# A change to a kernel

A Trainium2 kernel in Tile. Each change is traced through the code before it is run; then its result is given, and at the end why.

## The inputs

From the reference program:

~~~python
D_MODEL = 1024
BATCH = 1
SEQ = 512
DEPTH = 2
GRID_W = 64
CTX_LEN = 256
N_MIXERS = 2
N_MOD = 6
EPS = 1e-6
D_RNN = 1280
RG_BLOCKS = 10
RG_BLOCK_W = D_RNN // RG_BLOCKS
CONV_W = 4
CONV_PAD_L = 2
CONV_PAD_R = CONV_W - 1 - CONV_PAD_L
RG_C = 8.0
RG_A_MIN = 0.9
RG_A_MAX = 0.999
ML_HEADS = 8
ML_DQK = D_MODEL // (2 * ML_HEADS)
ML_DV = D_MODEL // ML_HEADS
ML_CHUNK = 64
ML_QK_W = ML_HEADS * ML_DQK
ML_V_W = ML_HEADS * ML_DV
ML_IN_W = 2 * ML_QK_W + ML_V_W + D_MODEL + 4 * ML_HEADS
ML_FGATE_BIAS_LO = 3.0
ML_FGATE_BIAS_HI = 6.0
N_GROUPS = 4
EXPERTS_PER_GROUP = 8
N_EXPERTS = N_GROUPS * EXPERTS_PER_GROUP
TOP_K = 2
D_EXPERT = 512
MOE_BLOCK = 128
kernel_name = 'bidir_rglru_mlstm_hier_moe_prefix_dit'
~~~

The reference program's inputs, by name, type and shape:

~~~text
x: float32 [1, 512, 1024]
c: float32 [1, 1024]
ctx: float32 [1, 256, 1024]
c_ctx: float32 [1024]
l0_ada_w: float32 [1024, 6144]
l0_ada_b: float32 [6144]
l0_norm1_g: float32 [1024]
l0_norm2_g: float32 [1024]
l0_rg_w_in: float32 [1024, 2560]
l0_rg_conv_w: float32 [4, 1280]
l0_rg_conv_b: float32 [1280]
l0_rg_w_a: float32 [2, 10, 128, 128]
l0_rg_b_a: float32 [2, 1280]
l0_rg_w_x: float32 [2, 10, 128, 128]
l0_rg_b_x: float32 [2, 1280]
l0_rg_lambda: float32 [2, 1280]
l0_rg_w_out: float32 [1280, 1024]
l0_moe_w_grp: float32 [1024, 4]
l0_moe_b_grp: float32 [4]
l0_moe_w_exp: float32 [1024, 32]
l0_moe_b_exp: float32 [32]
l0_moe_w_gate: float32 [32, 1024, 512]
l0_moe_w_up: float32 [32, 1024, 512]
l0_moe_w_down: float32 [32, 512, 1024]
l1_ada_w: float32 [1024, 6144]
l1_ada_b: float32 [6144]
l1_norm1_g: float32 [1024]
l1_norm2_g: float32 [1024]
l1_ml_w_in: float32 [1024, 3104]
l1_ml_b_gates: float32 [32]
l1_ml_norm_g: float32 [1024]
l1_ml_w_out: float32 [1024, 1024]
l1_moe_w_grp: float32 [1024, 4]
l1_moe_b_grp: float32 [4]
l1_moe_w_exp: float32 [1024, 32]
l1_moe_b_exp: float32 [32]
l1_moe_w_gate: float32 [32, 1024, 512]
l1_moe_w_up: float32 [32, 1024, 512]
l1_moe_w_down: float32 [32, 512, 1024]
final_norm_g: float32 [1024]
~~~

## The kernel

This version passes the check below. Parts that the changes do not touch are left out, as marked.

~~~python
from contextlib import ExitStack
import concourse.bass as bass
import concourse.tile as tile
from concourse import mybir
F32 = mybir.dt.float32
F32R = mybir.dt.float32r
BF = mybir.dt.bfloat16
I32 = mybir.dt.int32
AF = mybir.ActivationFunctionType
OP = mybir.AluOpType
AX = mybir.AxisListType
PSUM = bass.MemoryType.PSUM
ET = mybir.EngineType
P = 128
D = 1024
KD = D // P
SEQ = 512
CTX = 256
NTOK = SEQ + CTX
NT0 = NTOK // P
# ... lines 21 to 26 left out
NE = 32
NG = 4
EG = 8
F = 512
CAP = 64
NPAIR = NE // 2
BIG = 1.0e30
class Net:
# ... lines 35 to 40 left out
    def consts(self, ctx):
        tc, nc = self.tc, self.nc
        cp = ctx.enter_context(tc.tile_pool(name="consts", bufs=1))
# ... lines 44 to 50 left out
        self.before = cp.tile([P, P], BF, name="before")
        nc.vector.tensor_scalar(self.before, jp, 0.0, None, op0=OP.is_gt)
# ... lines 53 to 62 left out
        self.iota64 = cp.tile([P, P], F32, name="iota64")
        nc.gpsimd.iota(self.iota64.rearrange("p (a b) -> p a b", a=2), pattern=[[0, 2], [1, 64]], base=0,
                       channel_multiplier=0, allow_small_or_imprecise_dtypes=True)
        self.iotat = cp.tile([P, NTOK], F32, name="iotat")
        nc.gpsimd.iota(self.iotat, pattern=[[1, NTOK]], base=1, channel_multiplier=0,
                       allow_small_or_imprecise_dtypes=True)
# ... lines 69 to 71 left out
    def ada_cond(self):
# ... lines 73 to 75 left out
        with tc.tile_pool(name="cond", bufs=1) as p, tc.tile_pool(name="condp", bufs=1, space=PSUM) as pp:
# ... lines 77 to 81 left out
            pt = pp.tile([P, 16], F32, name="pt")
# ... lines 83 to 91 left out
        ps = psum.tile([P, 512], F32, name="pg")
# ... lines 93 to 100 left out
        ps2 = psum.tile([P, 512], F32, name="pg")
# ... lines 102 to 130 left out
    def norm_T(self, l, xt, hhi, hlo, lat_perm, psum, work):
# ... lines 132 to 139 left out
        for k in range(KD):
            pt = psum.tile([P, 2, 512], F32, name="pa")
# ... lines 142 to 158 left out
    def rg_small(self, l=0):
# ... lines 160 to 163 left out
        with tc.tile_pool(name="sv", bufs=1) as p, tc.tile_pool(name="svp", bufs=1, space=PSUM) as pp:
# ... lines 165 to 172 left out
            pt = pp.tile([P, 126], F32, name="ptsv")
# ... lines 174 to 198 left out
    def rg_mixer(self, ctx_y):
        tc, nc, A = self.tc, self.nc, self.A
        self.y = ctx_y.tile([P, NB, NTOK], F32, name="yrg")
        with ExitStack() as st:
            hp = st.enter_context(tc.tile_pool(name="h0", bufs=1))
            wsp = st.enter_context(tc.tile_pool(name="ws", bufs=3))
            hhi = hp.tile([P, KD, NTOK], F32R, name="hhi")
            hlo = hp.tile([P, KD, NTOK], F32R, name="hlo")
            pa = st.enter_context(tc.tile_pool(name="pa", bufs=2, space=PSUM))
            pb = st.enter_context(tc.tile_pool(name="pb", bufs=2, space=PSUM))
            with tc.tile_pool(name="n0", bufs=1) as wk:
# ... lines 210 to 213 left out
                nxt = self.ada_load(0, 0, wsp), self.ada_load(0, 1, wsp)
                for n in range(8):
                    w, nxt = nxt[0], nxt[1:]
                    if n + 2 < 8:
                        nxt = nxt + (self.ada_load(0, n + 2, wsp),)
# ... lines 219 to 221 left out
            with tc.tile_pool(name="m0", bufs=2) as wk, tc.tile_pool(name="m1", bufs=1) as w1:
                def load(c0):
                    w = wsp.tile([P, KD, 256], F32, name="ws")
                    nc.sync.dma_start(w, A["l0_rg_w_in"][:, c0:c0 + 256].rearrange("(k p) f -> p k f", p=P))
                    return w
                def proj(wt, c):
                    hi = wk.tile([P, KD, P], F32R, name="whi")
                    lo = wk.tile([P, KD, P], F32R, name="wlo")
# ... lines 230 to 238 left out
                def stage_a(s, w):
                    for c in range(2):
# ... lines 241 to 250 left out
                        for o, i, n in ((0, 0, CTX), (CTX, 258, SEQ)):
                            nc.scalar.activation(u[:, o:o + n], up[:, i:i + n], AF.Identity,
                                                 scale=self.cw[:, 0, b:b + 1], bias=self.cb[:, b:b + 1])
# ... lines 254 to 257 left out
                def stage_b(s, wg):
                    q4, a4, i4 = [], [], []
                    for c in range(2):
# ... lines 261 to 263 left out
                            ps = pb.tile([P, 1024], F32, name="pg")
# ... lines 265 to 267 left out
                        for d in range(2):
                            v = d * NB + b
                            ps = gate(2 * d)
                            tr = wk.tile([P, NTOK], F32, name="tr")
# ... lines 272 to 288 left out
                    for q in q4:
                        nc.scalar.activation(q, q, AF.Sqrt, scale=-0.25)
                    for q, a, i, d in zip(q4, a4, i4, (0, 1, 0, 1)):
                        nc.vector.tensor_mul(q, q, i)
                        if d == 0:
                            nc.vector.tensor_tensor_scan(i, a, q, 0.0, op0=OP.mult, op1=OP.add)
                        else:
                            nc.vector.tensor_tensor_scan(i[:, 0:CTX][:, ::-1], a[:, 0:CTX][:, ::-1],
                                                         q[:, 0:CTX][:, ::-1], 0.0, op0=OP.mult, op1=OP.add)
                            nc.vector.tensor_tensor_scan(i[:, CTX:NTOK][:, ::-1], a[:, CTX:NTOK][:, ::-1],
                                                         q[:, CTX:NTOK][:, ::-1], i[:, 0:1], op0=OP.mult, op1=OP.add)
# ... lines 300 to 315 left out
                wu = load(DR)
                ada_w = []
                wg = {}
                for s in range(NS + 1):
# ... lines 320 to 323 left out
                    if s >= 1:
                        wc = load(256 * (s - 1))
                    if s + 1 < NS:
                        wu = load(DR + 256 * (s + 1))
# ... lines 328 to 332 left out
    def rg_out(self, x):
# ... lines 334 to 336 left out
        with tc.tile_pool(name="ro", bufs=1) as w1, tc.tile_pool(name="ro2", bufs=2) as wk, \
                tc.tile_pool(name="rop", bufs=4, space=PSUM) as pp:
            wo = w1.tile([P, NB, D], F32, name="wo")
# ... lines 340 to 342 left out
            gt = w1.tile([P, 2, D], F32, name="gt1")
            for i in range(2):
                self.mod_bcast(gt[:, i, :], 0, 0, i)
            for t in range(NT0):
                for h in range(2):
# ... lines 348 to 351 left out
                    tmp = wk.tile([P, 512], F32, name="tmp")
                    g = gt[:, 1 if t < 2 else 0, h * 512:(h + 1) * 512]
                    nc.vector.tensor_mul(tmp, ps, g)
                    xs = x[:, t, h * 512:(h + 1) * 512]
                    nc.vector.tensor_add(xs, xs, tmp)
    def moe_prep(self, l, x, NT, rt):
        tc, nc, A = self.tc, self.nc, self.A
        off = NT0 - NT
        hd = self.hd[l]
        lg = rt.tile([P, NT, 36], F32, name="lg")
        with ExitStack() as st:
            w1 = st.enter_context(tc.tile_pool(name="mp1", bufs=1))
            wk = st.enter_context(tc.tile_pool(name="mp2", bufs=2))
            pp = st.enter_context(tc.tile_pool(name="mpp", bufs=2, space=PSUM))
            z = w1.tile([1, D], F32, name="zrow")
            nc.vector.memset(z, 0.0)
            nc.sync.dma_start(hd[0:1, :], z)
            wr = w1.tile([P, KD, 36], F32, name="wr")
# ... lines 370 to 376 left out
            g2 = w1.tile([P, len(conds), D], F32, name="g2b")
            sh = w1.tile([P, len(conds), D], F32, name="sh2b")
# ... lines 379 to 381 left out
            for t in range(NT):
                i = 1 if l == 0 and t < 2 else 0
                xs = x[:, off + t, :]
                h = wk.tile([P, D], F32, name="h2")
                ss = wk.tile([P, 1], F32, name="ss2")
                nc.scalar.activation(h, xs, AF.Square, accum_out=ss)
                self.rstd(ss, 1, D)
                nc.vector.scalar_tensor_tensor(h, xs, ss, g2[:, i, :], op0=OP.mult, op1=OP.mult)
                nc.vector.tensor_add(h, h, sh[:, i, :])
                nc.sync.dma_start(hd[1 + t * P:1 + (t + 1) * P, :], h)
                hT = wk.tile([P, KD, P], F32, name="h2T")
                for a in range(2):
                    pt = pp.tile([P, 4, P], F32, name="pt")
                    for k in range(4):
                        nc.tensor.transpose(pt[:, k, :], h[:, (4 * a + k) * P:(4 * a + k + 1) * P], self.ident)
                    nc.scalar.activation(hT[:, 4 * a:4 * a + 4, :], pt, AF.Copy)
                pl = pp.tile([P, 36], F32, name="pl")
                for k in range(KD):
                    nc.tensor.matmul(pl, hT[:, k, :], wr[:, k, :], start=k == 0, stop=k == KD - 1)
                nc.vector.tensor_add(lg[:, t, :], pl, rb)
            def bc(a, *shape):
                return a.to_broadcast([P, NT] + list(shape))
# ... lines 404 to 407 left out
            V.tensor_reduce(m.rearrange("p t o -> p (t o)"), gl, AX.X, OP.max)
# ... lines 409 to 412 left out
            V.tensor_reduce(psel.rearrange("p t o -> p (t o)"), eg, AX.X, OP.add)
            V.reciprocal(psel, psel)
            pos = w1.tile([P, NE], F32, name="pos")
            nc.gpsimd.iota(pos, pattern=[[1, NE]], base=0, channel_multiplier=0,
                           allow_small_or_imprecise_dtypes=True)
            def first(vals, n, oh, mx, tag):
                V.tensor_reduce(mx.rearrange("p t o -> p (t o)"), vals, AX.X, OP.max)
                V.tensor_tensor(oh, vals, bc(mx, n), OP.is_lt)
                pn = pos[:, 0:n].unsqueeze(1).to_broadcast([P, NT, n])
                V.scalar_tensor_tensor(oh, oh, 64.0, pn, op0=OP.mult, op1=OP.add)
                mi = w1.tile([P, NT, 1], F32, name="mi" + tag)
                V.tensor_reduce(mi.rearrange("p t o -> p (t o)"), oh, AX.X, OP.min)
                V.tensor_tensor(oh, pn, bc(mi, n), OP.is_equal)
            og = w1.tile([P, NT, NG], F32, name="og")
            first(gl, NG, og, m, "g")
            V.tensor_scalar(og, og, 1.0, BIG, op0=OP.subtract, op1=OP.mult)
            e1 = w1.tile([P, NT, NE], F32, name="e1")
            V.tensor_add(e1.rearrange("p t (g e) -> p t g e", e=EG), el.rearrange("p t (g e) -> p t g e", e=EG),
                         og.unsqueeze(3).to_broadcast([P, NT, NG, EG]))
            m1 = w1.tile([P, NT, 1], F32, name="m1")
            o1 = w1.tile([P, NT, NE], F32, name="o1")
            first(e1, NE, o1, m1, "a")
            V.scalar_tensor_tensor(e1, o1, -BIG, e1, op0=OP.mult, op1=OP.add)
            m2 = w1.tile([P, NT, 1], F32, name="m2")
            o2 = w1.tile([P, NT, NE], F32, name="o2")
            first(e1, NE, o2, m2, "b")
            V.tensor_sub(m2, m2, m1)
            nc.scalar.activation(m2, m2, AF.Exp)
            V.tensor_scalar(m1, m2, 1.0, None, op0=OP.add)
            V.reciprocal(m1, m1)
            V.tensor_mul(m1, m1, psel)
            V.tensor_mul(m2, m2, m1)
            wt = w1.tile([P, NT, NE], F32, name="wt")
            V.tensor_mul(wt, o1, bc(m1, NE))
            V.tensor_mul(e1, o2, bc(m2, NE))
            V.tensor_add(wt, wt, e1)
            asg = w1.tile([P, NT, NE], BF, name="asg")
            V.tensor_add(asg, o1, o2)
            cum = w1.tile([P, NT, NE], BF, name="cum")
            V.memset(cum[:, 0, :], 0.0)
            for t in range(1, NT):
                V.tensor_add(cum[:, t, :], cum[:, t - 1, :], asg[:, t - 1, :])
            tot = w1.tile([P, NE], BF, name="tot")
            V.tensor_add(tot, cum[:, NT - 1, :], asg[:, NT - 1, :])
            pr = pp.tile([P, NT, NE], F32, name="pt")
            nc.tensor.matmul(pr, self.before, asg, start=True, stop=False)
# ... lines 459 to 466 stand in the diff
            V.tensor_scalar(self.rk, self.rk, -1.0, None, op0=OP.add)
            self.tb = rt.tile([P, NT, 2], BF, name="tb")
            for t in range(NT):
                nc.gpsimd.memset(self.tb[:, t, 0:1], float(P * t))
            V.tensor_scalar(self.tb[:, :, 1:2], self.pidx.unsqueeze(1).to_broadcast([P, NT, 1]), 1.0, None, op0=OP.add)
            self.wp = rt.tile([P, NT, NE, 3], BF, name="wp")
            for j in range(3):
# ... lines 474 to 520 stand in the diff
        V = nc.vector
        with ExitStack() as st:
            rt = st.enter_context(tc.tile_pool(name="rt", bufs=1))
            pieces = {}
            def piece(name, e, h):
                w = wring.tile([P, 4, F], F32, name="wring")
                if name == "down":
                    w = w.rearrange("p a b -> p (a b)").rearrange("p (j d) -> p j d", j=2)
                    src = A[f"l{l}_moe_w_down"][e, h * 256:(h + 1) * 256, :].rearrange("(p j) d -> p j d", j=2)
                else:
                    src = A[f"l{l}_moe_w_{name}"][e, h * 512:(h + 1) * 512, :].rearrange("(p j) f -> p j f", j=4)
                nc.sync.dma_start(w, src)
                pieces[name, e, h] = w
            order = []
            for p in range(NPAIR):
                for h in range(2):
                    for n in ("gate", "up"):
                        for i in range(2):
                            order.append((n, 2 * p + i, h))
                for h in range(2):
                    for i in range(2):
                        order.append(("down", 2 * p + i, h))
            self.moe_prep(l, x, NT, rt)
            wk = st.enter_context(tc.tile_pool(name="mw", bufs=2))
            w1 = st.enter_context(tc.tile_pool(name="mw1", bufs=1))
            pgu = st.enter_context(tc.tile_pool(name="pgu", bufs=1, space=PSUM))
            pdn = st.enter_context(tc.tile_pool(name="pdn", bufs=1, space=PSUM))
            ptr = st.enter_context(tc.tile_pool(name="ptr", bufs=2, space=PSUM))
            psc = st.enter_context(tc.tile_pool(name="psc", bufs=2, space=PSUM))
            conds = (0, 1) if l == 0 else (0,)
# ... lines 551 to 587 stand in the diff
                    for n, ps in (("gate", pg), ("up", pu)):
                        for j in range(4):
                            for i in range(2):
# ... lines 591 to 621 stand in the diff
                    for n, ps in (("gate", pg), ("up", pu)):
                        for j in range(4):
                            for i in range(2):
# ... lines 625 to 636 stand in the diff
                        for i in range(2):
# ... lines 638 to 664 stand in the diff
        W = A["l1_ml_w_in"]
        self.qT = sp.tile([P, 4, SEQ], F32, name="qT")
        self.kT = sp.tile([P, 4, SEQ], F32, name="kT")
        self.kt = sp.tile([P, NT0, 512], F32, name="kt")
        self.v1 = sp.tile([P, NT0, 8, 129], F32, name="v1")
        self.og = sp.tile([P, 4, D], F32, name="og")
        self.li = sp.tile([64, NTOK], F32, name="li")
        self.lf = sp.tile([64, NTOK], F32, name="lf")
        nc.gpsimd.memset(self.v1[:, :, :, 128:129], 1.0)
        with ExitStack() as st:
            hp = st.enter_context(tc.tile_pool(name="h1", bufs=1))
            wsp = st.enter_context(tc.tile_pool(name="ws1", bufs=2))
            hhi = hp.tile([P, KD, NTOK], F32R, name="hhi")
            hlo = hp.tile([P, KD, NTOK], F32R, name="hlo")
            pa = st.enter_context(tc.tile_pool(name="pa1", bufs=2, space=PSUM))
            pb = st.enter_context(tc.tile_pool(name="pb1", bufs=2, space=PSUM))
            with tc.tile_pool(name="n1", bufs=1) as wk:
                self.norm_T(1, x, hhi, hlo, True, pa, wk)
            with tc.tile_pool(name="i1", bufs=2) as wk, tc.tile_pool(name="i2", bufs=1) as w1:
                ng = w1.tile([P, D], F32, name="ng")
                g = A["l1_ml_norm_g"]
                nc.sync.dma_start(ng, bass.AP(tensor=g.tensor, offset=g.offset, ap=[[0, P], [1, D]]))
                def load(c0, n):
                    w = wsp.tile([P, KD, n], F32, name="ws")
                    nc.sync.dma_start(w, W[:, c0:c0 + n].rearrange("(k p) f -> p k f", p=P))
                    return w
                def split(w, n=256):
                    parts = []
                    for a in range(2):
                        hi = wk.tile([P, 4, n], F32R, name="whi", bufs=3)
                        lo = wk.tile([P, 4, n], F32R, name="wlo", bufs=3)
                        self.split(hi, lo, w[:, 4 * a:4 * a + 4, :], nc.gpsimd)
                        parts.append((hi, lo))
                    return parts
                def chan(ps, parts, c, t0, t1):
                    for k in range(KD):
                        hi, lo = parts[k // 4]
                        for j, (w, h) in enumerate(((hi, hhi), (hi, hlo), (lo, hhi))):
                            nc.tensor.matmul(ps, w[:, k % 4, c * P:(c + 1) * P], h[:, k, t0:t1],
                                             start=k == 0 and j == 0, stop=k == KD - 1 and j == 2)
                def toks(ps, parts, t):
                    for k in range(KD):
                        hi, lo = parts[k // 4]
                        for j, (w, h) in enumerate(((hi, hhi), (hi, hlo), (lo, hhi))):
                            nc.tensor.matmul(ps, h[:, k, t * P:(t + 1) * P], w[:, k % 4, :],
                                             start=k == 0 and j == 0, stop=k == KD - 1 and j == 2)
                wg0 = w1.tile([P, KD, 32], F32, name="wg0")
# ... lines 712 to 717 left out
                wgp = wsp.tile([P, KD, 4, 32], F32, name="ws")
# ... lines 719 to 722 left out
                chan(ps[:, 1, :], parts, 0, CTX, NTOK)
                chan(ps[:, 0, 256:512], parts, 0, 0, CTX)
# ... lines 725 to 729 left out
                for i in range(12):
                    parts = split(load(256 * i, 256))
                    if i < 4:
                        for c in range(2):
                            blk = 2 * (i % 2) + c
                            ps = pa.tile([P, 512], F32, name="pa")
                            chan(ps, parts, c, CTX, NTOK)
                            if i < 2:
                                nc.scalar.activation(self.qT[:, blk, :], ps, AF.Copy, scale=0.125)
                            else:
                                nc.scalar.activation(self.kT[:, blk, :], ps, AF.Copy)
                        if i >= 2:
                            for t in range(2):
                                ps = pa.tile([P, 512], F32, name="pa")
                                toks(ps[:, 0:256], parts, t)
                                nc.scalar.activation(self.kt[:, t, 256 * (i - 2):256 * (i - 1)], ps[:, 0:256], AF.Copy)
                    elif i < 8:
                        for t in range(NT0):
# ... lines 748 to 750 left out
                            nc.scalar.activation(self.v1[:, t, h:h + 2, 0:128],
                                                 ps[:, 0:256].rearrange("p (h e) -> p h e", e=128), AF.Copy)
                    else:
                        for t in range(4):
                            ps = pa.tile([P, 512], F32, name="pa")
                            toks(ps[:, 0:256], parts, 2 + t)
                            c = slice(256 * (i - 8), 256 * (i - 7))
# ... lines 758 to 761 left out
    def ml_att(self, st, yT):
        tc, nc = self.tc, self.nc
        V = nc.vector
        w1 = st.enter_context(tc.tile_pool(name="at1", bufs=1))
        rows = tc.tile_pool(name="rows", bufs=1)
        rw = rows.__enter__()
        ppo = st.enter_context(tc.tile_pool(name="ato", bufs=2, space=PSUM))
        ppw = st.enter_context(tc.tile_pool(name="atw", bufs=2, space=PSUM))
        pps = st.enter_context(tc.tile_pool(name="ats", bufs=2, space=PSUM))
# ... lines 771 to 773 left out
        V.scalar_tensor_tensor(ab, lf, -1.0, lf, op0=OP.mult, op1=OP.max)
        nc.scalar.activation(ab, ab, AF.Exp, scale=-1.0)
        V.tensor_scalar(ab, ab, 1.0, None, op0=OP.add)
        nc.scalar.activation(ab, ab, AF.Ln)
        V.scalar_tensor_tensor(lf, lf, 0.0, ab, op0=OP.min, op1=OP.subtract)
        ones = rw.tile([64, CTX], F32, name="ones")
# ... lines 780 to 782 left out
        chunks = [(0, CTX)] + [(CTX + P * c, CTX + P * c + P) for c in range(4)]
        for d, (a, z) in enumerate(dirs):
            sg = 1 if d == 0 else -1
            segs = [(0, NTOK)] if d == 0 else [(0, CTX), (CTX, NTOK)]
            for i, (s, e) in enumerate(segs):
                V.tensor_tensor_scan(m[a:z, s:e][:, ::sg], lf[a:z, s:e][:, ::sg], li[a:z, s:e][:, ::sg],
                                     0.0 if i == 0 else m[a:z, 0:1], op0=OP.add, op1=OP.max)
            for s, e in chunks:
                V.tensor_tensor_scan(fc[a:z, s:e][:, ::sg], ones[a:z, 0:e - s], lf[a:z, s:e][:, ::sg], 0.0,
                                     op0=OP.mult, op1=OP.add)
# ... lines 793 to 799 left out
        nc.scalar.activation(emn, m[:, CTX:NTOK], AF.Exp, scale=-1.0)
        for d, (a, z) in enumerate(dirs):
            for c, (s, e) in enumerate(chunks):
                end = e - 1 if d == 0 else s
                if c > 0:
                    prev = s - 1 if d == 0 else (e if c < 4 else 0)
                    nc.scalar.activation(win[a:z, s - CTX:e - CTX], g[a:z, s:e], AF.Exp, bias=m[a:z, prev:prev + 1])
# ... lines 807 to 810 left out
        sT = w1.tile([P, NT0, 64], F32, name="sT")
        for src, dst, o, n in ((wst, sT, 0, NT0), (r, rT, CTX, 4), (emn, eT, 0, 4)):
            pt = ppw.tile([P, 512], F32, name="pw")
            for t in range(n):
                nc.tensor.transpose(pt[:, 64 * t:64 * t + 64], src[:, o + t * P:o + t * P + P], self.ident[0:64, 0:64])
            V.tensor_copy(dst, pt[:, 0:64 * n].rearrange("p (t h) -> p t h", h=64))
        for t in range(4):
            pt = ppw.tile([P, 512], F32, name="pw")
            for b in range(4):
                nc.tensor.transpose(pt[:, b * P:(b + 1) * P], self.kT[:, b, t * P:(t + 1) * P], self.ident)
            nc.scalar.activation(self.kt[:, 2 + t, :], pt, AF.Copy)
        qw = w1.tile([P, 2, 4, SEQ], F32, name="qw")
        selh = rw.tile([64, 2, 8, 64], F32, name="selh")
        for d, (a, z) in enumerate(dirs):
            V.tensor_copy(selh[:, d], self.ident[0:64, a:a + 8].unsqueeze(2).to_broadcast([64, 8, 64]))
# ... lines 826 to 835 left out
        wk = st.enter_context(tc.tile_pool(name="at2", bufs=2))
        C = w1.tile([P, 2, 4, 4, 129], F32, name="C")
        for d in range(2):
            seq = [(0, 1)] + ([(2,), (3,), (4,)] if d == 0 else [(5,), (4,), (3,)])
            for i, ts in enumerate(seq):
                pc = ppo.tile([P, 2, 512], F32, name="po")
                kws = []
                for t in ts:
                    kw = wk.tile([P, 8, 64], F32, name="kw", bufs=3)
                    V.tensor_mul(kw, self.kt[:, t, :].rearrange("p (h e) -> p h e", e=64),
                                 sT[:, t, 32 * d:32 * d + 8].unsqueeze(2).to_broadcast([P, 8, 64]))
                    kws.append(kw)
                for b in range(4):
                    for j, t in enumerate(ts):
                        for hh in range(2):
                            h = 2 * b + hh
                            nc.tensor.matmul(pc[64 * hh:64 * hh + 64, b // 2, 129 * (b % 2):129 * (b % 2) + 129],
                                             kws[j][:, h, :], self.v1[:, t, h, :], start=j == 0, stop=j == len(ts) - 1)
                cn = i if d == 0 else 3 - i
                for b in range(4):
                    src = pc[:, b // 2, 129 * (b % 2):129 * (b % 2) + 129]
                    if i == 0:
                        V.tensor_copy(C[:, d, cn, b, :], src)
                    else:
                        cp = cn - 1 if d == 0 else cn + 1
                        V.scalar_tensor_tensor(C[:, d, cn, b, :], C[:, d, cp, b, :], dec[:, d, b, cp:cp + 1], src,
                                               op0=OP.mult, op1=OP.add)
        mask = w1.tile([P, 2, P], BF, name="mask")
        jp = w1.tile([P, P], F32, name="jp2")
        nc.gpsimd.iota(jp, pattern=[[1, P]], base=0, channel_multiplier=-1, allow_small_or_imprecise_dtypes=True)
        V.tensor_scalar(mask[:, 0, :], jp, 0.0, -BIG, op0=OP.is_lt, op1=OP.mult)
        V.tensor_scalar(mask[:, 1, :], jp, 0.0, -BIG, op0=OP.is_gt, op1=OP.mult)
        hs = w1.tile([P, 4, 8, P], F32, name="hs")
        for h in range(8):
            b, q0 = h // 2, 64 * (h % 2)
            ps = pps.tile([P, 512], F32, name="ps")
            for c in range(4):
                cs = slice(c * P, (c + 1) * P)
                nc.tensor.matmul(ps[:, cs], self.kT[q0:q0 + 64, b, cs], self.qT[q0:q0 + 64, b, cs], start=True, stop=True)
            pd = []
            for d in range(2):
                row = 32 * d + h
                pw = ppw.tile([P, 512], F32, name="pw")
                nc.tensor.matmul(pw, self.ident[0:64, row:row + 1].to_broadcast([64, P]), g[:, CTX:NTOK],
                                 start=True, stop=False)
                nc.tensor.matmul(pw, self.identb, mask[:, d, :].unsqueeze(1).to_broadcast([P, 4, P]),
# ... lines 882 to 886 left out
                pd.append(w)
            for cp in range(2):
                po = ppo.tile([P, 2, 512], F32, name="po")
                for j in range(2):
                    c = 2 * cp + j
                    for d in range(2):
                        o = po[:, j, 129 * d:129 * d + 129]
                        nc.tensor.matmul(o, pd[d][:, c, :], self.v1[:, 2 + c, h, :], start=True, stop=False)
# ... lines 895 to 897 left out
                V.scalar_tensor_tensor(den, po[:, :, 128:258:129], -1.0, eT[:, 2 * cp:2 * cp + 2, h:64:32],
                                       op0=OP.mult, op1=OP.max)
                V.tensor_tensor(den, den, po[:, :, 128:258:129], OP.max)
                V.reciprocal(den, den)
                for j in range(2):
                    c = 2 * cp + j
                    V.tensor_scalar(hs[:, c, h, :], po[:, j, 0:128], den[:, j, 0:1], None, op0=OP.mult)
                    V.scalar_tensor_tensor(hs[:, c, h, :], po[:, j, 129:257], den[:, j, 1:2], hs[:, c, h, :],
                                           op0=OP.mult, op1=OP.add)
        for c in range(4):
# ... lines 908 to 910 left out
            V.tensor_reduce(ss, sq, AX.X, OP.add)
            self.rstd(ss, 8, P)
            V.tensor_mul(sq, hs[:, c], ss.unsqueeze(2).to_broadcast([P, 8, P]))
            V.tensor_mul(sq.rearrange("p h e -> p (h e)"), sq.rearrange("p h e -> p (h e)"), self.og[:, c, :])
            for a in range(2):
                pt = ppw.tile([P, 4, P], F32, name="pw")
                for k in range(4):
                    nc.tensor.transpose(pt[:, k, :], sq[:, 4 * a + k, :], self.ident)
                for k in range(4):
                    dst = yT[:, 4 * a + k, :].rearrange("p (r w) -> p r w", w=GRID_W)[:, :, 16 * c:16 * c + 16]
                    nc.scalar.activation(dst, pt[:, k, :].rearrange("p (w r) -> p r w", r=ROWS), AF.Copy)
    def ml_out(self, x, yT):
        tc, nc, A = self.tc, self.nc, self.A
        with tc.tile_pool(name="mo", bufs=1) as w1, tc.tile_pool(name="mo2", bufs=2) as wk, \
                tc.tile_pool(name="mop", bufs=4, space=PSUM) as pp:
            wo = w1.tile([P, KD, D], F32, name="wo1")
# ... lines 927 to 929 left out
            gt = w1.tile([P, D], F32, name="gt11")
            self.mod_bcast(gt, 1, 0, 0)
            for t in range(4):
                for h in range(2):
                    ps = pp.tile([P, 512], F32, name="po1")
                    for k in range(KD):
                        nc.tensor.matmul(ps, yT[:, k, t * P:(t + 1) * P], wo[:, k, h * 512:(h + 1) * 512],
                                         start=k == 0, stop=k == KD - 1)
                    tmp = wk.tile([P, 512], F32, name="tmp1")
                    nc.vector.tensor_mul(tmp, ps, gt[:, h * 512:(h + 1) * 512])
                    xs = x[:, 2 + t, h * 512:(h + 1) * 512]
                    nc.vector.tensor_add(xs, xs, tmp)
    def final(self, x):
        tc, nc, A = self.tc, self.nc, self.A
        with tc.tile_pool(name="fin", bufs=2) as wk, tc.tile_pool(name="fin1", bufs=1) as w1:
            fg = w1.tile([P, D], F32, name="fg")
            g = A["final_norm_g"]
            nc.sync.dma_start(fg, bass.AP(tensor=g.tensor, offset=g.offset, ap=[[0, P], [1, D]]))
            for t in range(4):
                xs = x[:, 2 + t, :]
                y = wk.tile([P, D], F32, name="yf")
                ss = wk.tile([P, 1], F32, name="ssf")
                nc.scalar.activation(y, xs, AF.Square, accum_out=ss)
                self.rstd(ss, 1, D)
                nc.vector.scalar_tensor_tensor(y, xs, ss, fg, op0=OP.mult, op1=OP.mult)
                nc.sync.dma_start(self.out[0, t * P:(t + 1) * P, :], y)
def body(tc, A, out, upto=None, dbg=None):
    nc = tc.nc
    with ExitStack() as ctx:
        n = Net(tc, A, out)
        n.consts(ctx)
        n.ada_cond()
        n.rg_small()
        ypool = tc.tile_pool(name="ypool", bufs=1, side="right")
        yp = ypool.__enter__()
        n.rg_mixer(yp)
        xp = ctx.enter_context(tc.tile_pool(name="xp", bufs=1))
        x = xp.tile([P, NT0, D], F32, name="xres")
        n.rg_out(x)
        ypool.__exit__(None, None, None)
# ... lines 970 to 977 stand in the diff
        lat = lambda a: a.rearrange("(t p) d -> p t d", p=P)
        sp = tc.tile_pool(name="store", bufs=1, side="right")
        store = sp.__enter__()
        n.ml_in(x, store)
        with tc.tile_pool(name="yTp", bufs=1) as yTp:
            yT = yTp.tile([P, KD, SEQ], F32, name="yT")
            with ExitStack() as st:
                n.ml_att(st, yT)
            n.ml_out(x, yT)
        sp.__exit__(None, None, None)
# ... lines 988 to 995 stand in the diff
_INS = ["x", "c", "ctx", "c_ctx"]
for _l, _m in ((0, ["rg_w_in", "rg_conv_w", "rg_conv_b", "rg_w_a", "rg_b_a", "rg_w_x", "rg_b_x", "rg_lambda",
                    "rg_w_out"]),
               (1, ["ml_w_in", "ml_b_gates", "ml_norm_g", "ml_w_out"])):
    _INS += [f"l{_l}_{_n}" for _n in ["ada_w", "ada_b", "norm1_g", "norm2_g"] + _m +
             ["moe_w_grp", "moe_b_grp", "moe_w_exp", "moe_b_exp", "moe_w_gate", "moe_w_up", "moe_w_down"]]
_INS.append("final_norm_g")
def kernel(**inputs):
    import numpy as np
    import concourse.bacc as bacc
    from concourse.bass_utils import run_bass_kernel_spmd
    nc = bacc.Bacc("TRN2", target_bir_lowering=False, num_devices=1)
    arrays, A = {}, {}
    for name in _INS:
        a = np.ascontiguousarray(inputs[name])
        arrays[f"in_{name}_dram"] = a
        A[name] = nc.dram_tensor(f"in_{name}_dram", a.shape, mybir.dt.from_np(a.dtype), kind="ExternalInput").ap()
    out = nc.dram_tensor("out_0_dram", (1, SEQ, D), F32, kind="ExternalOutput").ap()
    with tile.TileContext(nc) as tc:
# ... lines 1015 to 1017 left out
~~~

## The check

Each version is built for the chip and then run in the instruction-level simulator with its race detector on. The run must end, and the outputs must be finite and agree with the reference within bounds. A version can fail by a data race, a semaphore race, a deadlock, NaN or inf, wrong values, a read of memory that it has not written, or a refusal by the build. The simulator fills memory that was never written with NaN and refuses most reads of bytes that still belong to an earlier tile. Tile gives a tile its slot at its first write; tiles of one tag take their slots in the order in which the code first writes them, while other ready work may be reordered; a deadlock over slots is found when the kernel is built. The race detector takes semaphore waits and drains, with what follows from them, as order. Queue order serves between TensorE's matmuls and transposes, except in the row-tile case below; on another engine it does not order a compute instruction's write after an earlier compute instruction's read, whatever the distance. It also counts as data races, when nothing orders them, two engines on one PSUM bank and 32-partition quadrant, reads included; two matmuls from different row tiles of one tiling mode into one bank and quadrant; and two Pool instructions in which different Q7 cores both read or both write the same 16 partitions, the cores being counted from each operand's start partition. A wait on an engine's compute instruction covers its earlier compute instructions. Most reads of SBUF or PSUM bytes last written under another tensor's name are refused, padding included.

## Change 1, to the kernel above

~~~diff
--- before.py
+++ after.py
@@ -459,8 +459,9 @@
             nc.tensor.matmul(pr, self.onesb, cum, start=False, stop=True)
             pc = pp.tile([P, NE], F32, name="pl")
             nc.tensor.matmul(pc, self.onesb, tot, start=True, stop=True)
-            self.cnt = rt.tile([1, NE], I32, name="cnt")
-            V.tensor_copy(self.cnt, pc[0:1, :])
+            self.cnt = rt.tile([1, NE + NPAIR], I32, name="cnt")
+            V.tensor_copy(self.cnt[:, 0:NE], pc[0:1, :])
+            V.tensor_reduce(self.cnt[:, NE:], pc[0:1, :].rearrange("p (a b) -> p a b", b=2), AX.X, OP.max)
             self.rk = rt.tile([P, NE, NT], F32, name="rk")
             rkv = self.rk.rearrange("p e t -> p t e")
             V.scalar_tensor_tensor(rkv, pr, 1.0, asg, op0=OP.add, op1=OP.mult)
@@ -474,47 +475,7 @@
                 V.tensor_copy(self.wp[:, :, :, j], wt)
                 if j < 2:
                     V.tensor_sub(wt, wt, self.wp[:, :, :, j])
-    def slots(self, l, NT, e0, ne, off, dup, pool, psum):
-        nc = self.nc
-        V = nc.vector
-        M = 2 * CAP
-        oh = pool.tile([P, NT, 2, CAP], BF, name="oh")
-        rk = self.rk[:, e0:e0 + ne, :]
-        if off is not None:
-            r2 = pool.tile([P, 1, NT], F32, name="rkoff")
-            if isinstance(off, float):
-                V.tensor_scalar(r2, rk, off, None, op0=OP.subtract)
-            else:
-                V.tensor_scalar(r2, rk, off, None, op0=OP.subtract)
-            rk = r2
-        rk = rk.rearrange("p e t -> p t e").unsqueeze(3).to_broadcast([P, NT, ne, CAP])
-        if ne == 1:
-            for i in range(2):
-                V.tensor_tensor(oh[:, :, i:i + 1, :], self.iota64[:, 0:CAP].unsqueeze(1).unsqueeze(1)
-                                .to_broadcast([P, NT, 1, CAP]), rk, OP.is_equal)
-        else:
-            V.tensor_tensor(oh, self.iota64[:, 0:CAP].unsqueeze(1).unsqueeze(1).to_broadcast([P, NT, 2, CAP]),
-                            rk, OP.is_equal)
-        ps = psum.tile([P, 8], F32, name="tr")
-        for c, rhs in ((0, lambda t: self.tb[:, t, :]), (2, lambda t: self.wp[:, t, e0, :])) + \
-                (((5, lambda t: self.wp[:, t, e0 + 1, :]),) if ne == 2 else ()):
-            n = 2 if c == 0 else 3
-            for t in range(NT):
-                nc.tensor.matmul(ps[:, c:c + n], oh[:, t].rearrange("p a b -> p (a b)"), rhs(t),
-                                 start=t == 0, stop=t == NT - 1)
-        s = pool.tile([P, 8], F32, name="slot")
-        nc.scalar.activation(s, ps, AF.Copy) if ne == 2 else nc.scalar.activation(s[:, 0:5], ps[:, 0:5], AF.Copy)
-        r = pool.tile([P, 2], F32, name="slotr")
-        V.tensor_add(r[:, 0:1], s[:, 0:1], s[:, 1:2])
-        idx = pool.tile([P, 1], I32, name="idx")
-        V.tensor_copy(idx, r[:, 0:1])
-        for lo, hi, c in (((0, P, 2),) if ne == 1 else ((0, CAP, 2), (CAP, P, 5))):
-            V.tensor_add(s[lo:hi, 0:1], s[lo:hi, c:c + 1], s[lo:hi, c + 1:c + 2])
-            V.tensor_add(r[lo:hi, 1:2], s[lo:hi, 0:1], s[lo:hi, c + 2:c + 3])
-        oht = pool.tile([P, NT * P], F32R, name="oht")
-        V.tensor_scalar(oht, self.iotat[:, 0:NT * P], r[:, 0:1], None, op0=OP.is_equal)
-        return idx, r[:, 1:2], oht
-    def moe(self, l, x, NT, wring):
+    def moe(self, l, x, NT, wring, nring):
         tc, nc, A = self.tc, self.nc, self.A
         off = NT0 - NT
         hd = self.hd[l]
@@ -551,37 +512,80 @@
             gt = w1.tile([P, len(conds), D], F32, name="gt2b")
             for i in conds:
                 self.mod_bcast(gt[:, i, :], l, 3, i)
+            st.enter_context(tc.manual_schedule(engines={ET.PE, ET.DVE, ET.Activation, ET.Pool}))
+            def table(e0, ne, off):
+                M = 2 * CAP
+                oh = wk.tile([P, NT, 2, CAP], BF, name="oh")
+                rk = self.rk[:, e0:e0 + ne, :]
+                if off is not None:
+                    r2 = wk.tile([P, 1, NT], F32, name="rkoff")
+                    V.tensor_scalar(r2, rk, off, None, op0=OP.subtract)
+                    rk = r2
+                rk = rk.rearrange("p e t -> p t e").unsqueeze(3).to_broadcast([P, NT, ne, CAP])
+                io = self.iota64[:, 0:CAP].unsqueeze(1).unsqueeze(1).to_broadcast([P, NT, ne, CAP])
+                for i in range(0, 2, ne):
+                    V.tensor_tensor(oh[:, :, i:i + ne, :], io, rk, OP.is_equal)
+                def mm():
+                    ps = ptr.tile([P, 8], F32, name="tr")
+                    for c in range(1 + ne):
+                        o = ps[:, 0:2] if c == 0 else ps[:, 3 * c - 1:3 * c + 2]
+                        for t in range(NT):
+                            rhs = self.tb[:, t, :] if c == 0 else self.wp[:, t, e0 + c - 1, :]
+                            nc.tensor.matmul(o, oh[:, t].rearrange("p a b -> p (a b)"), rhs,
+                                             start=t == 0, stop=t == NT - 1)
+                    s = wk.tile([P, 8], F32, name="slot")
+                    n = 2 + 3 * ne
+                    nc.scalar.activation(s[:, 0:n], ps[:, 0:n], AF.Copy)
+                    r = wk.tile([P, 4], F32, name="slotr", bufs=8)
+                    V.tensor_add(r[:, 0:1], s[:, 0:1], s[:, 1:2])
+                    idx = wk.tile([P, 1], I32, name="idx", bufs=3)
+                    V.tensor_copy(idx, r[:, 0:1])
+                    for lo, hi, c in (((0, P, 2),) if ne == 1 else ((0, CAP, 2), (CAP, P, 5))):
+                        V.tensor_add(s[lo:hi, 0:1], s[lo:hi, c:c + 1], s[lo:hi, c + 1:c + 2])
+                        V.tensor_add(r[lo:hi, 1:2], s[lo:hi, 0:1], s[lo:hi, c + 2:c + 3])
+                    if l == 0:
+                        V.tensor_scalar(r[:, 2:3], r[:, 0:1], CTX + 0.5, r[:, 1:2], op0=OP.is_lt, op1=OP.mult)
+                        V.tensor_sub(r[:, 1:2], r[:, 1:2], r[:, 2:3])
+                    return idx, r
+                return mm
+            def onehot(r):
+                oht = w1.tile([P, NT * P], F32R, name="oht")
+                V.tensor_scalar(oht, self.iotat[:, 0:NT * P], r[:, 0:1], None, op0=OP.is_equal)
+                return oht
             def gather(idx, n):
-                xg = wk.tile([P, D], F32, name="xg")
+                xg = w1.tile([P, D], F32, name="xg")
                 nc.gpsimd.indirect_dma_start(out=xg[0:n, :], out_offset=None, in_=hd,
                                              in_offset=bass.IndirectOffsetOnAxis(ap=idx[0:n, 0:1], axis=0))
-                xT = wk.tile([P, KD, P], F32, name="xT")
+                return xg
+            def tokens_T(xg, n, xT=None):
+                if xT is None:
+                    xT = w1.tile([P, KD, P], F32, name="xT")
                 for h in range(2):
                     pt = ptr.tile([P, 4, P], F32, name="tr")
                     for j in range(4):
                         nc.tensor.transpose(pt[:, j, 0:n], xg[0:n, h * 512 + j:h * 512 + 512:4], self.ident[0:n, 0:n])
                     nc.scalar.activation(xT[:, 4 * h:4 * h + 4, 0:n], pt[:, :, 0:n], AF.Copy)
                 return xT
-            def hidden(pg, pu, n):
-                s = wk.tile([P, F], F32, name="sg")
-                nc.scalar.activation(s[:, 0:n], pg[:, 0:n], AF.Silu)
-                V.tensor_mul(s[:, 0:n], s[:, 0:n], pu[:, 0:n])
-                return s
             def scatter_tile(t, h, lhsT, ys):
                 ps = psc.tile([P, 512], F32, name="ps")
                 for i, y in enumerate(ys):
                     nc.tensor.matmul(ps, lhsT, y, start=i == 0, stop=i == len(ys) - 1)
-                tmp = wk.tile([P, 512], F32, name="tmp")
-                V.tensor_mul(tmp, ps, gt[:, 1 if l == 0 and t < 2 else 0, h * 512:(h + 1) * 512])
                 xs = x[:, off + t, h * 512:(h + 1) * 512]
-                V.tensor_add(xs, xs, tmp)
-            def ysplit(yh, yl, ps, w):
-                nc.scalar.activation(yh, ps, AF.Copy, scale=w)
-                V.scalar_tensor_tensor(yl, ps, w, yh.bitcast(F32), op0=OP.mult, op1=OP.subtract)
-            def pair(p):
+                V.tensor_add(xs, xs, ps)
+            def weigh(yh, yl, ps, r, cols):
+                for ph, (a, z), c in cols:
+                    y = w1.tile([P, 512], F32, name="yw")[a:z]
+                    V.scalar_tensor_tensor(y, ps[a:z, ph, :], r[a:z, 1:2], gt[a:z, 0, c * 512:(c + 1) * 512],
+                                           op0=OP.mult, op1=OP.mult)
+                    if l == 0:
+                        y2 = w1.tile([P, 512], F32, name="yw2")[a:z]
+                        V.scalar_tensor_tensor(y2, ps[a:z, ph, :], r[a:z, 2:3], gt[a:z, 1, c * 512:(c + 1) * 512],
+                                               op0=OP.mult, op1=OP.mult)
+                        V.tensor_add(y, y, y2)
+                    nc.scalar.activation(yh[a:z, ph, :], y, AF.Copy)
+                    V.tensor_sub(yl[a:z, ph, :], y, yh[a:z, ph, :].bitcast(F32))
+            def gate_up(p, xT, fill):
                 e = (2 * p, 2 * p + 1)
-                idx, w, oht = self.slots(l, NT, e[0], 2, None, False, wk, ptr)
-                xT = gather(idx, P)
                 pg = pgu.tile([P, F], F32, name="pg")
                 pu = pgu.tile([P, F], F32, name="pu")
                 for h in range(2):
@@ -591,31 +595,49 @@
                                 nc.tensor.matmul(ps[64 * i:64 * i + 64, :], xT[:, 4 * h + j, 64 * i:64 * i + 64],
                                                  pieces[n, e[i], h][:, j, :], start=h == 0 and j == 0,
                                                  stop=h == 1 and j == 3)
-                s = hidden(pg, pu, F)
-                hT = wk.tile([P, 4, P], F32, name="hT")
+                            if fill:
+                                fill.pop(0)()
+                s = wk.tile([P, F], F32, name="sg")
+                nc.scalar.activation(s, pg, AF.Silu)
+                V.tensor_mul(s, s, pu)
+                return s
+            def down(p, s, r, between):
+                e = (2 * p, 2 * p + 1)
+                oht = onehot(r)
+                hT = w1.tile([P, 4, P], F32, name="hT")
                 pt = ptr.tile([P, 4, P], F32, name="tr")
                 for h in range(2):
                     for j in range(2):
                         nc.tensor.transpose(pt[:, 2 * h + j, :], s[:, 256 * h + j:256 * h + 256:2], self.ident)
-                nc.scalar.activation(hT, pt, AF.Copy)
+                    nc.scalar.activation(hT[:, 2 * h:2 * h + 2, :], pt[:, 2 * h:2 * h + 2, :], AF.Copy)
+                between()
                 pd = pdn.tile([P, 2, 512], F32, name="pd")
-                for h in range(2):
-                    for j in range(2):
-                        for c in range(2):
+                yh = w1.tile([P, 2, 512], F32R, name="yh")
+                yl = w1.tile([P, 2, 512], F32R, name="yl")
+                for c in range(2):
+                    for h in range(2):
+                        for j in range(2):
                             for i in range(2):
                                 nc.tensor.matmul(pd[64 * i:64 * i + 64, c, :], hT[:, 2 * h + j, 64 * i:64 * i + 64],
                                                  pieces["down", e[i], h][:, j, c * 512:(c + 1) * 512],
                                                  start=h == 0 and j == 0, stop=h == 1 and j == 1)
-                yh = wk.tile([P, 2, 512], F32R, name="yh")
-                yl = wk.tile([P, 2, 512], F32R, name="yl")
-                for c in range(2):
-                    ysplit(yh[:, c, :], yl[:, c, :], pd[:, c, :], w)
+                    weigh(yh, yl, pd, r, ((c, (0, P), c),))
+                todo = []
                 for t in range(NT):
                     for c in range(2):
-                        scatter_tile(t, c, oht[:, t * P:(t + 1) * P], (yh[:, c, :], yl[:, c, :]))
-            def more(e, off):
-                idx, w, oht = self.slots(l, NT, e, 1, off, True, wk, ptr)
-                xT = gather(idx, CAP)
+                        todo.append(lambda t=t, c=c: scatter_tile(t, c, oht[:, t * P:(t + 1) * P],
+                                                                  (yh[:, c, :], yl[:, c, :])))
+                return todo
+            hm = [w1.tile([P, 2, P], F32, name=f"hm{i}") for i in range(2)]
+            rm = [w1.tile([P, 4], F32, name=f"rm{i}") for i in range(2)]
+            sm = w1.tile([P, 256], F32, name="sm")
+            def more_up(e, off):
+                idx, r = table(e, 1, off)()
+                nw = 3 if l == 0 else 2
+                V.tensor_copy(rm[e % 2][:, 0:nw], r[:, 0:nw])
+                xg = gather(idx, CAP)
+                xT = w1.tile([P, KD, CAP], F32, name="xT2")
+                tokens_T(xg, CAP, xT)
                 pg = pgu.tile([P, F], F32, name="pg")
                 pu = pgu.tile([P, F], F32, name="pu")
                 for h in range(2):
@@ -625,12 +647,17 @@
                                 nc.tensor.matmul(ps[64 * i:64 * i + 64, 0:256], xT[:, 4 * h + j, 0:CAP],
                                                  pieces[n, e, h][:, j, 256 * i:256 * i + 256],
                                                  start=h == 0 and j == 0, stop=h == 1 and j == 3)
-                s = hidden(pg, pu, 256)
-                hT = wk.tile([P, 4, P], F32, name="hT")
+                s = sm
+                nc.scalar.activation(s[:, 0:256], pg[:, 0:256], AF.Silu)
+                V.tensor_mul(s[:, 0:256], s[:, 0:256], pu[:, 0:256])
                 pt = ptr.tile([P, 4, P], F32, name="tr")
                 for j in range(2):
                     nc.tensor.transpose(pt[:, j, :], s[:, j:256:2], self.ident)
-                nc.scalar.activation(hT[:, 0:2, :], pt[:, 0:2, :], AF.Copy)
+                nc.scalar.activation(hm[e % 2], pt[:, 0:2, :], AF.Copy)
+            def more_down(e):
+                hT, r = hm[e % 2], rm[e % 2]
+                oht = w1.tile([P, NT * P], F32R, name="oht2")
+                V.tensor_scalar(oht, self.iotat[:, 0:NT * P], r[:, 0:1], None, op0=OP.is_equal)
                 pd = pdn.tile([P, 2, 512], F32, name="pd")
                 for h in range(2):
                     for j in range(2):
@@ -638,27 +665,58 @@
                             nc.tensor.matmul(pd[64 * i:64 * i + 64, 0, :], hT[:, j, 64 * h:64 * h + 64],
                                              pieces["down", e, h][:, j, i * 512:(i + 1) * 512],
                                              start=h == 0 and j == 0, stop=h == 1 and j == 1)
-                yh = wk.tile([P, 2, 512], F32R, name="yh")
-                yl = wk.tile([P, 2, 512], F32R, name="yl")
-                ysplit(yh[:, 0, :], yl[:, 0, :], pd[:, 0, :], w)
+                yh = w1.tile([P, 1, 512], F32R, name="yh2")
+                yl = w1.tile([P, 1, 512], F32R, name="yl2")
+                weigh(yh, yl, pd, r, ((0, (0, CAP), 0), (0, (CAP, P), 1)))
                 for t in range(NT):
                     for c in range(2):
-                        r = slice(64 * c, 64 * c + 64)
-                        scatter_tile(t, c, oht[r, t * P:(t + 1) * P], (yh[r, 0, :], yl[r, 0, :]))
+                        k = slice(64 * c, 64 * c + 64)
+                        scatter_tile(t, c, oht[k, t * P:(t + 1) * P], (yh[k, 0, :], yl[k, 0, :]))
             roff = w1.tile([P, 1], F32, name="roff")
+            tabs, xgs = {}, {}
+            order = order[::-1]
+            def load(n):
+                for _ in range(n):
+                    if order:
+                        piece(*order.pop())
+            load(nring)
+            tabs[0] = table(0, 2, None)()
+            xgs[0] = gather(tabs[0][0], P)
+            tabs[1] = table(2, 2, None)()
+            xT = tokens_T(xgs[0], P)
+            xgs[1] = gather(tabs[1][0], P)
+            todo = []
             for p in range(NPAIR):
-                for o in order[12 * p:12 * p + 12]:
-                    piece(*o)
-                pair(p)
-                for e in (2 * p, 2 * p + 1):
-                    n = nc.values_load(self.cnt[0:1, e:e + 1], min_val=0, max_val=NT * P)
-                    with tc.If(n > CAP):
-                        more(e, float(CAP))
-                        with tc.If(n > 2 * CAP):
-                            V.memset(roff, 2.0 * CAP)
-                            with tc.For_i(2 * CAP, n, CAP):
-                                more(e, roff)
-                                V.tensor_scalar(roff, roff, float(CAP), None, op0=OP.add)
+                s = gate_up(p, xT, todo)
+                if p + 1 < NPAIR:
+                    xT = tokens_T(xgs[p + 1], P)
+                m = nc.values_load(self.cnt[0:1, NE + p:NE + p + 1], min_val=0, max_val=NT * P)
+                with tc.If(m > CAP):
+                    for e in (2 * p, 2 * p + 1):
+                        n = nc.values_load(self.cnt[0:1, e:e + 1], min_val=0, max_val=NT * P)
+                        with tc.If(n > CAP):
+                            with tc.If(n > 2 * CAP):
+                                V.memset(roff, 2.0 * CAP)
+                                with tc.For_i(2 * CAP, n, CAP):
+                                    more_up(e, roff)
+                                    more_down(e)
+                                    V.tensor_scalar(roff, roff, float(CAP), None, op0=OP.add)
+                            more_up(e, float(CAP))
+                load(8)
+                nxt = table(2 * p + 4, 2, None) if p + 2 < NPAIR else None
+                def between():
+                    if nxt:
+                        tabs[p + 2] = nxt()
+                        xgs[p + 2] = gather(tabs[p + 2][0], P)
+                todo = down(p, s, tabs[p][1], between)
+                with tc.If(m > CAP):
+                    for e in (2 * p, 2 * p + 1):
+                        n = nc.values_load(self.cnt[0:1, e:e + 1], min_val=0, max_val=NT * P)
+                        with tc.If(n > CAP):
+                            more_down(e)
+                load(4)
+            for f in todo:
+                f()
     def ml_in(self, x, sp):
         tc, nc, A = self.tc, self.nc, self.A
         V = nc.vector
@@ -970,8 +1028,8 @@
         if upto == "rg":
             nc.sync.dma_start(dbg["x"].rearrange("(t p) d -> p t d", p=P), x)
             return
-        with tc.tile_pool(name="wring", bufs=12) as wring:
-            n.moe(0, x, NT0, wring)
+        with tc.tile_pool(name="wring", bufs=14) as wring:
+            n.moe(0, x, NT0, wring, 14)
         if upto == "moe0":
             nc.sync.dma_start(dbg["x"].rearrange("(t p) d -> p t d", p=P), x)
             return
@@ -988,8 +1046,8 @@
         if upto == "ml":
             nc.sync.dma_start(lat(dbg["x"]), x[:, 2:6, :])
             return
-        with tc.tile_pool(name="wring2", bufs=12) as wring:
-            n.moe(1, x, 4, wring)
+        with tc.tile_pool(name="wring2", bufs=14) as wring:
+            n.moe(1, x, 4, wring, 14)
         if upto == "all":
             nc.sync.dma_start(lat(dbg["x"]), x[:, 2:6, :])
         n.final(x)
~~~

### Trace

1. Hunks in order.
- H1: `cnt` grows to `[1, NE + NPAIR]` I32; a VectorE max-reduce of PSUM `pc` fills `cnt[:, NE:]`.
- H2: `slots` is removed; `moe` gains `nring`.
- H3: `tc.manual_schedule` for PE, DVE, ACT, Pool; new `table`/`mm` (tags `oh`, `rkoff`, `slot`, `slotr` bufs 8, `idx` bufs 3, PSUM `tr`), `onehot` (`oht` in `w1`), `xg` and `xT` move to `w1` (bufs 1), `weigh` (`yw`, `yw2`); `tmp` is removed.
- H4: `gate_up` pops scatter closures; `down` copies `pt` in halves; `hT`, `yh`, `yl` move to `w1`; `hm0/1`, `rm0/1`, `sm`, `xT2` are new.
- H5: `more_up` writes `sm`, `hm`; `more_down` uses `oht2`.
- H6: `yh2`, `yl2`; pipelined pair loop with two `If(m > CAP)` blocks per pair; `load`.
- H7, H8: `wring` and `wring2` go from 12 to 14 slots.

2. H1. The input is `[1, 16, 2]` fp32 in PSUM, one PSUM input, output int32 in SBUF. `pc` is written whole by its matmul. Counts are at most 768, exact in fp32. Both readers are VectorE, so no second engine reads the bank. The Trainium skill does not say whether the builder accepts an int32 output for a reduce; this stays a small refusal risk.

3. SBUF per partition in layer 0, NT = 6, in KiB. `wring` 14 × 8 = 112; `x` 24; `gt` 8.
- `w1`: `xg` 4, `xT` 4, `xT2` 2, `oht` 3, `oht2` 3, `hT` 2, `yh`+`yl` 8, `yh2`+`yl2` 4, `yw`+`yw2` 4, `hm` 2, `sm` 1, total 37.
- `wk`: `oh` 3, `sg` 4, small tiles under 2. `rt` about 3.
- Sum about 193, plus constants (`iotat` 3, several `[P, P]` tiles).
- Before, `wk` held 2 × (1.5 + 3 + 4 + 4 + 2 + 2 + 2 + 4 + 4) = 53 against 46 now, so the growth is 16 − 7 = 9.
- During `moe_prep`: 112 + 24 + 3 + `g2`/`sh` 16 + `h2`/`h2T` 16 + `zrow` 4 + about 6 = 181.
The constants and `self.*` tiles are partly left out, so the total cannot be formed in bytes. The printed part lies about 10 KiB under 208.

4. PSUM: `pg`, `pu` 2 banks, `pd` 2, `tr` 2, `ps` 2, total 8, no new tag. Do `pg` and `pd` cross an `If`? `pg`/`pu` end at `V.tensor_mul(s, s, pu)` before the first `If`; `pd` ends in `weigh` before the second. Neither is live when the inner tile of its tag wants the slot.

5. Weight ring, 14 slots. `load(14)` takes 12 pieces of pair 0 and 2 of pair 1.
- p = 0: after the first `If` the 8 gate/up pieces are finished; `load(8)` takes pieces 14 to 21: the other six gate/up pieces of pair 1 and its two h = 0 down pieces. Live: 4 + 2 + 8 = 14.
- After the second `If`, `load(4)` takes 22 to 25 into the four down slots. The state equals the start, shifted by 12.
- p = 14: `load(4)` reaches 14 + 12·15 = 194 > 192 and stops at the end of `order`; pair 15 is complete.
`more_up` reads gate/up pieces before `load(8)`, `more_down` reads down pieces before `load(4)`; inside `For_i`, down pieces of pair p are already loaded. No load waits on a later instruction.

6. Single-slot tiles under fixed order.
- `xg`: gather(1) is written after `tokens_T(xgs[0])`. At trip p, `tokens_T(xgs[p + 1])` precedes the first `If`, so the slot is free for the gather in `more_up`; `xgs[p + 2]` is written later in `between`.
- `xT`: rewritten after the gate/up matmuls of p; its transposes and ScalarE copies follow those matmuls. `more_up` uses `xT2`, leaving it intact.
- `oht`, `yh`, `yl` of pair p are read by `todo` in `gate_up(p + 1)`. There are 2·2·4 = 16 pops against 12 closures (8 in layer 1), if `if fill:` sits in the `j` loop as its indent shows; all run before `onehot` in `down(p + 1)`. After p = 15 the tail loop runs them. `more_down` has its own tags.
- `yw`: each tile is read by ScalarE Copy and `tensor_sub` before the next write.
- `oh` (2 slots): `table(2p + 4)` writes after the first `If`, consumed in `between`.
- `slotr`: `tabs[p]`, `tabs[p + 1]` live across the `If`, up to four more inside, 6 ≤ 8. `idx` is consumed at once.
- `sg`: `s` crosses the `If`; inside, `sm` is used.
No wait points forward in any queue.

7. Reads against writes. `r[:, 2:3]` is written and read only when `l == 0`; column 3 is never read, `nw` = 3 or 2. `s[:, 0:n]` with n = 8 or 5 matches the PSUM columns: c = 0 gives 0:2, c = 1 gives 2:5, c = 2 gives 5:8. `hm[e % 2]` and `rm[e % 2]` are written under `n > CAP` in the first block and read under the same condition in the second; `more_up(e, 64.0)` comes after the loop, so its values are the ones left. `xT2[:, :, 0:64]` is fully written. In `more_down`, `weigh` writes `yh2[0:64]` then `[64:128]`, both halves read with `k`. The SBUF inputs `r`, `gt`, `y`, `y2` all start at partition `a`.

8. Bank conflicts. In `down`, ScalarE copies `pt[:, 0:2]` and TensorE then writes `pt[:, 2:4]` in the same bank. Both lie in one tile, and Tile orders same-bank pairs of two engines within a tensor, so the h = 1 transposes wait for the copy. A transpose clears bits, not data, and nothing accumulates there. `pd[:, 0]` and `pd[:, 1]` are separate banks, so `weigh` on c = 0 beside matmuls on c = 1 is clean; `pd` is now read by VectorE only.

9. Accumulation. In `mm` the three groups share a bank but run one after another; the Trainium skill's page "PSUM — Partial Sum Buffer" states that `first_mm` clears bits and leaves data, so finished groups survive. Scatter matmuls between gate/up matmuls target `ps` banks and leave the bits of `pg`, `pu` alone. In `down`, groups i = 0, 1 cover partitions 0:64 and 64:128, different quadrants. In `more_down`, c = 0 and c = 1 come from different row tiles but get separate `ps` tiles.

10. Values. The token id is `P*t + pidx + 1`; context tokens are 1 to 256, so `is_lt` against 256.5 selects them. `r2` = w for context, `r1` = w − `r2`. Then y = ps·`r1`·`gt[0]` + ps·`r2`·`gt[1]`, which matches `1 if l == 0 and t < 2 else 0`. Each slot maps to one token, so the gate may be applied before the scatter. Empty slots have id 0, weight 0, gather the zero row and match no `iotat` entry. Overflow ranks: offsets 64, then 128 upward while below n, all covered. Adds into `x` are VectorE only and tracked by Tile.

11. Weighing. No certain fault appears. Open points are the unformed SBUF total, the int32 reduce output, and a register `m` used in two `If` blocks. The riskiest new access is the reuse of single-slot `xg` inside the `If`, closed by `xT = tokens_T(xgs[p + 1], P)` standing before it. A pass is expected; a refusal by the build is the next most likely.

Verdict before the run: it passes the check (chance of passing: 62 in 100).

### Result

The version passed the check.

## Why change 1 passed

A near version read memory that it had not written, or went out of bounds:

~~~text
RuntimeError: Attempt to read data for sbuf tensor slotr_7639 (id: 753) accessed memory that's potentially conflicting with
  - a1_2453 (line 279, 
~~~

From that version to this one:

~~~diff
--- before.py
+++ after.py
@@ -634,5 +634,6 @@
             def more_up(e, off):
                 idx, r = table(e, 1, off)()
-                V.tensor_copy(rm[e % 2], r)
+                nw = 3 if l == 0 else 2
+                V.tensor_copy(rm[e % 2][:, 0:nw], r[:, 0:nw])
                 xg = gather(idx, CAP)
                 xT = w1.tile([P, KD, CAP], F32, name="xT2")
~~~

The most exposed place is the new copy of the slot table in `more_up`. `r = wk.tile([P, 4], F32, name="slotr", bufs=8)` has four columns. `mm` writes `r[:, 0:1]` and `r[:, 1:2]` always, `r[:, 2:3]` only under `if l == 0`, and column 3 nowhere.

The lines `nw = 3 if l == 0 else 2` and `V.tensor_copy(rm[e % 2][:, 0:nw], r[:, 0:nw])` limit the read to the written columns. `more_down` and `weigh` then read columns 0 and 1 of `rm`, and column 2 only in layer 0.

The near version had `V.tensor_copy(rm[e % 2], r)`, which reads all four columns. Its message names `slotr_7639` as the tensor read and `a1_2453` as the conflicting tile, whose lines are not printed. The message gives neither instruction nor column. This copy is the only difference between the versions, and column 3 in layer 0 is the likely place.

The rule comes from the check and the message: most reads of bytes last written under another tensor's name are refused. No printed line uses column 3 of `rm`, so the wide copy would likely not change the outputs; on a chip that is not run, and neither is this version.

The trace in hindsight. Step 7 decided it: "column 3 is never read, `nw` = 3 or 2". Step 11 ranked the reuse of `xg` as riskiest, while the near version's failure lay in the copy of `r`.

The pass settles, for build and simulator only, the three open doubts: the SBUF total fits, the int32 output of the max-reduce is accepted, and `m` serves both `If` blocks.

Step 3 could not form its total because the constants are left out. Step 10 rested on `self.pidx` and `mod_bcast`, whose definitions are not printed, and step 6 assumed how `tc.manual_schedule` fixes the order.

To carry over. When a change saves a small table tile into a second tile to carry it across an `If`, list which columns are written under each value of the build-time conditions (here `l`). Compare that list with the width of the copy and with every later read of the saved tile.
